# A change to a kernel

A Trainium2 kernel in raw Bass. Each change is traced through the code before it is run; then its result is given, and at the end why.

## The inputs

From the reference program:

~~~python
D_MODEL = 1024
BATCH = 1
SEQ = 1024
DEPTH = 1
CHUNK = 64
N_MEM = 256
DN_HEADS = 4
DN_HEAD_DIM = 128
DN_WIDTH = DN_HEADS * DN_HEAD_DIM
CONV_K = 4
POOL_GROUPS = 4
POOL_WINDOWS = (2, 4, 8, 16)
POOL_WIDTH = D_MODEL // 2
POOL_GROUP_DIM = POOL_WIDTH // POOL_GROUPS
D_FF = 2816
XA_HEADS = 4
XA_HEAD_DIM = D_MODEL // XA_HEADS
LN_EPS = 1e-5
RMS_EPS = 1e-6
L2_EPS = 1e-6
ALPHA = (2.0 * DEPTH) ** 0.25
BETA_INIT = (8.0 * DEPTH) ** -0.25
OFF_QKV = 3 * DN_WIDTH
OFF_Z = OFF_QKV + DN_WIDTH
OFF_A = OFF_Z + DN_HEADS
OFF_B = OFF_A + DN_HEADS
OFF_POOL = OFF_B + POOL_WIDTH
OFF_GDN = OFF_POOL + D_MODEL
IN_COLS = OFF_GDN + D_MODEL
IN_SPLITS = (OFF_QKV, OFF_Z, OFF_A, OFF_B, OFF_POOL, OFF_GDN)
kernel_name = "hybrid_deltanet_pool_macaron_deepnorm"
~~~

The reference program's inputs, by name, type and shape:

~~~text
x: float32 [1, 1024, 1024]
mem: float32 [1, 256, 1024]
ffn1_w_gate: float32 [1, 1024, 2816]
ffn1_w_up: float32 [1, 1024, 2816]
ffn1_w_down: float32 [1, 2816, 1024]
ln1_g: float32 [1, 1024]
ln1_b: float32 [1, 1024]
w_in: float32 [1, 1024, 4616]
conv_w: float32 [1, 4, 1536]
a_log: float32 [1, 4]
dt_bias: float32 [1, 4]
dn_norm_w: float32 [1, 128]
w_dn_branch: float32 [1, 512, 1024]
pool_w: float32 [1, 4, 128, 128]
pool_scale: float32 [1, 512]
w_pool_branch: float32 [1, 512, 1024]
w_mix_out: float32 [1, 1024, 1024]
ln2_g: float32 [1, 1024]
ln2_b: float32 [1, 1024]
mem_ln_g: float32 [1, 1024]
mem_ln_b: float32 [1, 1024]
xa_wq: float32 [1, 1024, 1024]
xa_wk: float32 [1, 1024, 1024]
xa_wv: float32 [1, 1024, 1024]
xa_wo: float32 [1, 1024, 1024]
ln3_g: float32 [1, 1024]
ln3_b: float32 [1, 1024]
ffn2_w_gate: float32 [1, 1024, 2816]
ffn2_w_up: float32 [1, 1024, 2816]
ffn2_w_down: float32 [1, 2816, 1024]
ln4_g: float32 [1, 1024]
ln4_b: float32 [1, 1024]
~~~

## The kernel

This version passes the check below. Parts that the changes do not touch are left out, as marked.

~~~python
from contextlib import ExitStack
import numpy as np
import concourse.bass as bass
from concourse import mybir
P = 128
SEQ = 1024
D = 1024
KD = D // P
NT = SEQ // P
HALF = 512
D_FF = 2816
PAIRS = D_FF // (2 * P)
N_MEM = 256
MT = N_MEM // P
HEADS = 4
HD = 128
XD = 256
QKV = 3 * HEADS * HD
CONV_K = 4
GROUPS = 4
# ... lines 21 to 24 left out
ALPHA = 2.0 ** 0.25
# ... lines 26 to 39 left out
AX = mybir.AxisListType
# ... lines 41 to 44 left out
S_GATE = S_Z + 2
S_MIX = S_GATE + NT
S_XA = S_MIX + 4
S_FFN2 = S_XA + 4
S_END = S_FFN2 + 2 * PAIRS
# ... lines 50 to 53 left out
U_MIX = U_Z + 4
U_XA = U_MIX + 16
U_FFN2 = U_XA + 16
U_END = U_FFN2 + 4 * PAIRS
Q_MEM, Q_X = 0, 2 * MT
# ... lines 59 to 65 stand in the diff
Q_LN3 = Q_XA + 16 * 4
Q_FFN2 = Q_LN3 + 2 * NT
D_FFN1, D_MIX = 0, PAIRS
D_XA = D_MIX + 4
D_FFN2 = D_XA + 4
LAG = 3
REGION = {"ln1": Q_FFN1 + 16 * (PAIRS - 1), "ln2": Q_MIX + 16 * 3, "ln3": Q_XA + 16 * 3,
# ... lines 73 to 75 left out
    return REGION[name] + 2 * t + 2 * behind + n
def turned_tile(name, t, g):
    if name in ("mem", "x"):
# ... lines 79 to 84 stand in the diff
N_MASKS = M_LEV + LEVELS
def host_masks():
    i = np.arange(P)[:, None]
    j = np.arange(P)[None, :]
    m = np.zeros((P, N_MASKS, P), np.float32)
    m[:, M_ID] = i == j
# ... lines 91 to 104 left out
def build(nc, a):
    with ExitStack() as ctx:
        base = 16512
        place = {}
        def at(name, shape, dtype, where=None, offset=0):
            nonlocal base
            size = int(np.prod(shape[1:])) * 4
            if where is None:
                address = base
                base += (size + 31) // 32 * 32
            else:
                address = place[where] + offset
            place[name] = address
            return nc.alloc_sbuf_tensor_at(name, shape, dtype, offset=address)
        X = at("X", [P, NT, D], F32)
        XTh = at("XTh", [P, KD, SEQ], F32R)
        XTl = at("XTl", [P, KD, SEQ], F32R)
        GUraw = at("GUraw", [P, KD, 256], F32)
        GUh = at("GUh", [P, 2, KD, 256], F32R)
        GUl = at("GUl", [P, 2, KD, 256], F32R)
# ... lines 125 to 127 left out
        HTh = at("HTh", [P, 2, SEQ], F32R)
        HTl = at("HTl", [P, 2, SEQ], F32R)
        SIG = at("SIG", [P, 2, HALF], F32)
        H32 = at("H32", [P, 2, HALF], F32)
        PTh = at("PTh", [P, 2, HALF], F32R)
        PTl = at("PTl", [P, 2, HALF], F32R)
        LNG = at("LNG", [P, D], F32)
        LNB = at("LNB", [P, D], F32)
        MASK = at("MASK", [P, N_MASKS, P], F32)
# ... lines 137 to 142 left out
        PSCALE = at("PSCALE", [P, GROUPS], F32)
        DNW = at("DNW", [P, 1], F32)
        HPAR = at("HPAR", [P, 2, HEADS], F32)
        G_G, G_CUM, G_ECUM, G_ETAIL, G_ELAST, G_BETA, G_NBE = range(7)
        GT = at("GT", [P, NT, 7, HEADS], F32)
        GTN = [at("GTN0", [P, 7, HEADS], F32), at("GTN1", [P, 7, HEADS], F32)]
# ... lines 149 to 154 left out
        PR = at("PR", [P, 4, N_MEM], F32, "SIG")
        NEGMAX = at("NEGMAX", [P, 8], F32, "H32")
# ... lines 157 to 165 left out
        RAWP = at("RAWP", [P, 2, HALO + SEQ], F32, "DWraw")
        RAW = at("RAW", [P, 2, HALO + SEQ], F32, "DWraw", FRAMES)
        POOLW = at("POOLW", [P, GROUPS, P], F32, "DWraw", 2 * FRAMES)
        CACC = at("CACC", [P, 2, 2, HALF], F32, "HTh")
        WSUM = [at("WSUM0", [P, HALO + SEQ], F32, "DWraw", 2 * FRAMES + GROUPS * P * 4),
                at("WSUM1", [P, HALO + SEQ], F32, "HTl")]
        COUT = at("COUT", [P, 2, 2, HALF], F32, "SIG")
        MIXED = at("MIXED", [P, GROUPS, SEQ], F32, "PTh")
        ABRAW = at("ABRAW", [P, KD, 8], F32, "PTh")
        ABh = at("ABh", [P, KD, 8], F32R, "PTh", 256)
        ABl = at("ABl", [P, KD, 8], F32R, "PTh", 512)
        ABT = at("ABT", [P, NT, 8], F32, "PTh", 768)
# ... lines 178 to 183 stand in the diff
        GOUT = at("GOUT", [P, 4, HALF], F32, "SIG")
        spots = [place["DWraw"] + i * 2048 for i in range(20)] + [place["PTh"] + i * 2048 for i in range(8)]
        def delta(name, spot, count=1):
# ... lines 187 to 191 left out
        L, LT, T = delta("L", 3), delta("LT", 4), delta("T", 5)
        SQ, SQ2 = delta("SQ", 6), delta("SQ2", 7)
        E1, E2 = delta("E1", 6), delta("E2", 7)
        MM = [delta("MM0", 8), delta("MM1", 9)]
        two = lambda name, spot: [delta(name + str(i), spot + i) for i in range(2)]
        KT, QT, KDEC, VB, TT = two("KT", 10), two("QT", 12), two("KDEC", 14), two("VB", 16), two("TT", 18)
        ATT = two("ATT", 20)
        R, VN, QS, O, ST, ZS = (delta(x, 22 + i) for i, x in enumerate(("R", "VN", "QS", "O", "ST", "ZS")))
        OSQ, ON = R, QS
        PS = ctx.enter_context(nc.psum_tensor("PS", [P, 8, 512], F32))
        ident = MASK[:, M_ID, :]
# ... lines 203 to 206 left out
        x_scratch = nc.dram_tensor("x_scratch", [P, NT, D], F32, kind="Internal").ap()
# ... lines 208 to 214 left out
        def sem(name):
            if name not in sems:
                sems[name] = ctx.enter_context(nc.semaphore(name))
            return sems[name]
        gu_in, gu_hi, gu_lo = sem("gu_in"), sem("gu_hi"), sem("gu_lo")
        dw_in, dw_hi, dw_lo = sem("dw_in"), sem("dw_hi"), sem("dw_lo")
        unit_ready, unit_read = sem("unit_ready"), sem("unit_read")
        tile_ready, tile_read = sem("tile_ready"), sem("tile_read")
# ... lines 223 to 238 left out
        gate_in = [sem("gate_in0"), sem("gate_in1")]
        gated_b = sem("gated_b")
        kvh_in, kvh_used = sem("kvh_in"), sem("kvh_used")
        q_hi, q_lo, o_hi, o_lo = sem("q_hi"), sem("q_lo"), sem("o_hi"), sem("o_lo")
        s_ready, s_read, neg_max = sem("s_ready"), sem("s_read"), sem("neg_max")
        r_inv, p_norm = sem("r_inv"), sem("p_norm")
        pt_ready, pt_hi, pt_lo = sem("pt_ready"), sem("pt_hi"), sem("pt_lo")
        out_stored = sem("out_stored")
        x_spilled, x_back = sem("x_spilled"), sem("x_back")
        gp_ready, gp_read, gate_out = sem("gp_ready"), sem("gp_read"), sem("gate_out")
        gate_stored = [sem(f"gate_stored{i}") for i in range(4)]
        feat_hi, feat_lo, scan_lo = sem("feat_hi"), sem("feat_lo"), sem("scan_lo")
# ... lines 251 to 255 left out
        def _(sp):
# ... lines 257 to 316 left out
            sp.dma_start(x_scratch, X[:, :, :]).then_inc(x_spilled, 16)
# ... lines 318 to 333 left out
            sp.wait_ge(tile_read, Q_MIX + 4)
# ... lines 335 to 345 left out
                load_z_tile(n + 1)
            load_branch(S_MIX, 0)
            next_qkv_tile(NT - 1)
# ... lines 349 to 360 stand in the diff
                sp.wait_ge(gated_b, j * 8 + u + 1)
                sp.dma_start(GATE[:, u % 2, :, :], gate_v[:, :, j * 4 + 2 * s + c, h * HALF:(h + 1) * HALF])\
                    .then_inc(gate_in[u % 2], 16)
            for j in range(2):
                for s in range(2):
                    load_dw(D_MIX + 2 * j + s, wmo, (2 * j + s) * 256)
# ... lines 367 to 372 stand in the diff
                        load_cols(S_XA + s, rows(a["xa_wq"]), s * 256)
            load_ln("ln2", a["ln2_g"], a["ln2_b"])
            sp.wait_ge(ln_done, LN_BASE["ln2"] + NT)
            wo = a["xa_wo"][0]
            wg, wu = rows(a["ffn2_w_gate"]), rows(a["ffn2_w_up"])
            for s in range(4):
                sp.wait_ge(kvh_used, s + 1)
                for b in range(2):
                    sp.wait_ge(kv_stored[b], 16 * 5)
                sp.dma_start(KV[:, :, :, :, :].bitcast(F32), kv_scratch[s].rearrange("p v h (c n) -> p v h c n", c=2))\
                    .then_inc(kvh_in, 16)
# ... lines 384 to 388 left out
            sp.wait_ge(kvh_used, 5)
# ... lines 390 to 392 left out
            for t in range(NT):
                sp.wait_ge(ln_done, LN_BASE["ln4"] + t + 1)
                sp.dma_start(out_v[:, t, :], X[:, t, :]).then_inc(out_stored, 16)
            sp.wait_ge(out_stored, 16 * NT)
        @block.tensor
        def _(pe):
            mm = nc.tensor.matmul
            def split_product(out, terms):
                for i, (lh, ll, rh, rl) in enumerate(terms):
                    mm(out, lh, rh, start=(i == 0), stop=False)
                    mm(out, lh, rl, start=False, stop=False)
                    last = mm(out, ll, rh, start=False, stop=(i == len(terms) - 1))
                return last
            def unit(u, par, products):
                pe.wait_ge(unit_read, u + 1)
                for m, (terms, width) in enumerate(products):
                    last = split_product(PS[:, 2 * par + m, 0:width], terms)
                last.then_inc(unit_ready, 1)
            def feature_terms(s, m, h, ks=range(KD)):
                t = slice(h * HALF, (h + 1) * HALF)
                c = slice(m * P, (m + 1) * P)
                return [(GUh[:, s, k, c], GUl[:, s, k, c], XTh[:, k, t], XTl[:, k, t]) for k in ks]
            def slot_ready(n):
                pe.wait_ge(gu_lo, n + 2)
            def down_tile(t, n, q):
                tok, cs = slice(t * P, (t + 1) * P), slice(n * 512, (n + 1) * 512)
                split_product(PS[:, 4 + q % 4, :], [(HTh[:, c, tok], HTl[:, c, tok], DWh[:, c, cs], DWl[:, c, cs])
                                                    for c in range(2)]).then_inc(tile_ready, 1)
            def down(m, q0, qp, ready):
                pe.wait_ge(dw_lo, m + 2)
                for t in range(NT):
                    if t % 4 == 0:
                        ready(t // 4)
                    for n in range(2):
                        pe.wait_ge(tile_read, q0 + 2 * t + n + 1)
                        down_tile(t, n, qp + 2 * t + n)
# ... lines 429 to 447 left out
            def down_and_norm(m, name, ready, slot=None, u=None):
                pe.wait_ge(dw_lo, m + 2)
                for i in range(NT if slot is None else NT + LAG):
                    if i < NT:
                        if i % 4 == 0:
                            ready(i // 4)
                        for n in range(2):
                            q = sum_tile(name, i, n)
                            pe.wait_ge(tile_read, q + 1)
                            down_tile(i, n, q)
                    else:
                        if i == NT:
                            slot_ready(slot)
                            turned(name, 3)
                            pe.wait_ge(unit_read, u + 1)
                        first_unit(slot % 2, (i - NT) * 12, 12)
                    if slot is not None and i >= LAG:
                        pe.wait_ge(ln_done, LN_BASE[name] + i - LAG + 1)
                        transposes(name, i - LAG, X)
                if slot is not None:
                    first_unit(slot % 2, LAG * 12, 48 - LAG * 12)
                    turned(name, NT - 1)
            def ffn(s0, u0, d0, q0, h0, first_done, name, slot, u):
# ... lines 471 to 477 left out
                def pair(j, first=False):
                    units(j, first)
                    down(d0 + j, q0 + 16 * j, q0, lambda h: pe.wait_ge(h_lo, h0 + 4 * j + 3 + h + 2))
# ... lines 481 to 491 left out
            for s in range(8):
                pe.wait_ge(kw_lo, s + 1)
                if s < 4:
                    unit(s, s % 2, [([(GUh[:, s % 2, k, m * P:(m + 1) * P], GUl[:, s % 2, k, m * P:(m + 1) * P],
                                       MTh[:, k, :], MTl[:, k, :]) for k in range(KD)], N_MEM)
                                    for m in range(2)])
                else:
                    unit(s, s % 2, [([(MTh[:, k, m * P:(m + 1) * P], MTl[:, k, m * P:(m + 1) * P],
                                       GUh[:, s % 2, k, :], GUl[:, s % 2, k, :]) for k in range(KD)], XD)
                                    for m in range(2)])
                for t in X_AFTER.get(s, ()):
                    pe.wait_ge(x_in[t // 4], 16)
                    transposes("x", t, X)
            turned("x", NT - 1)
# ... lines 506 to 517 stand in the diff
                unit(U_P + 2 + h, h, [(feature_terms(1, m, h), HALF) for m in range(2)])
            pe.wait_ge(ab_done, 1)
            g = GT[:, :, G_G, :]
            mm(PS[:, 4, 0:NT * HEADS], MASK[:, M_UP, :], g, start=True, stop=True)
            mm(PS[:, 5, 0:NT * HEADS], MASK[:, M_ONE, :], g, start=True, stop=True).then_inc(sem("cum_ready"), 1)
            def project(n, first_u, count):
                with pe.Fori(0, count) as j:
                    for s in range(2):
                        slot_ready(n + 2 * j + s)
                        for h in range(2):
                            unit(first_u + 4 * j + 2 * s + h, h, [(feature_terms(s, m, h), HALF) for m in range(2)])
# ... lines 529 to 531 left out
            for g in range(GROUPS):
                pe.wait_ge(pooled, g + 1)
                for h in range(2):
                    q = Q_POOL + 2 * g + h
                    pe.wait_ge(tile_read, q + 1)
                    mm(PS[:, 4 + q % 4, :], POOLW[:, g, :], MIXED[:, g, h * HALF:(h + 1) * HALF],
                       start=True, stop=True).then_inc(tile_ready, 1)
            project(S_Z, U_Z, 1)
            def flip(bank, src, name):
                for h in range(HEADS):
                    last = nc.tensor.transpose(PS[:, bank, h * P:(h + 1) * P], src(h), ident)
                last.then_inc(sem(name), 1)
            def product(bank, lhsT, rhs, name):
                for h in range(HEADS):
                    last = mm(PS[:, bank, h * P:(h + 1) * P], lhsT(h), rhs(h), start=True, stop=True)
                last.then_inc(sem(name), 1)
            of = lambda t: (lambda h: t[:, h, :])
            def delta_step(n, m, par, scan, prep):
                new = 1 - par
                done = [0]
                def fill(count):
# ... lines 553 to 556 left out
                    for i in range(done[0], done[0] + count):
                        g, k3 = i // 24, i % 24
                        k, part = k3 // 3, k3 % 3
# ... lines 560 to 565 left out
                        ins = mm(PS[:, g % 2, :], w, x, start=(k3 == 0), stop=(k3 == 23))
# ... lines 567 to 618 left out
                if prep:
                    of_prep("lowT")
                    of_prep("att")
                    for lv in range(LEVELS):
# ... lines 623 to 627 left out
                        for h in range(HEADS):
                            last = mm(PS[:, 4, h * 64:(h + 1) * 64], LT[:, h, :], even(T[:, h, :]),
                                      start=True, stop=True)
                        last.then_inc(sem("lev_m_ps"), 1)
# ... lines 632 to 635 left out
                        for h in range(HEADS):
                            last = mm(PS[:, 5, h * 64:(h + 1) * 64], MM[lv % 2][:, h, :],
                                      odd(TT[new][:, h, :]), start=True, stop=True)
                        last.then_inc(sem("lev_pT"), 1)
# ... lines 640 to 645 left out
            pe.wait_ge(unit_read, U_MIX + 2)
            pe.wait_ge(tile_read, Q_MIX + 4)
# ... lines 648 to 655 left out
            for s in range(4):
                slot_ready(S_MIX + s)
                for c in range(2):
                    for h in range(2):
# ... lines 660 to 669 stand in the diff
                if s < 3:
# ... lines 671 to 710 stand in the diff
            op = nc.scalar.activation
            def split_gu(n, par):
                act.wait_ge(gu_in, n * 32 + 32)
                op(GUh[:, par, :, :], GUraw[:, :, :], ACT.Copy).then_inc(gu_hi, 1)
            def split_dw(m, q):
                act.wait_ge(dw_in, m * 32 + 32)
                act.wait_ge(tile_ready, q)
                op(DWh[:, :, :], DWraw[:, :, :], ACT.Copy).then_inc(dw_hi, 1)
            def unit_wait(u):
                act.wait_ge(unit_ready, u + 1)
            def transposed_hi(name, t, dst):
                for g in range(2):
                    q = turned_tile(name, t, g)
                    act.wait_ge(tile_ready, q + 1)
                    op(dst[:, 4 * g:4 * g + 4, t * P:(t + 1) * P],
                       PS[:, 4 + q % 4, :].rearrange("p (k t) -> p k t", k=4), ACT.Copy).then_inc(xt_hi, 1)
            def normalise(name, t, x):
                act.wait_ge(ln_scaled, LN_BASE[name] + t + 1)
                act.wait_ge(ln_rstd, LN_BASE[name] + t + 1)
                op(x[:, t, :], x[:, t, :], ACT.Copy, scale=RSTD[:, t:t + 1]).then_inc(ln_hat, 1)
            def layer_norm(name):
                last = name == "ln4"
# ... lines 733 to 846 left out
            def delta_step(n, m, par, scan, prep):
# ... lines 848 to 864 left out
                if scan:
                    of_scan("q_state")
                    for h in range(HEADS):
                        last = op(QS[:, h, :], PS[:, 7, h * P:(h + 1) * P], ACT.Copy,
                                  scale=GTN[par][:, G_ECUM, h:h + 1])
                    last.then_inc(sem("q_state_dec"), 1)
                    of_scan("v_new_ps")
                    copy(VN, 6, "v_new")
                if prep:
                    of_prep("dif_pos")
                    op(E1[:, :, :], E1[:, :, :], ACT.Exp, scale=-1.0).then_inc(sem("decay"), 1)
                    of_prep("dif_neg")
                    op(E2[:, :, :], E2[:, :, :], ACT.Exp).then_inc(sem("decayT"), 1)
# ... lines 878 to 882 left out
                    split_gu(S_GATE + 1 + m, par)
# ... lines 884 to 888 left out
                    for lv in range(LEVELS - 1):
                        act.wait_ge(sem("inv_ps"), m * (LEVELS - 1) + lv + 1)
                        copy(T, 2, "inv")
                        if lv == 2:
# ... lines 893 to 899 stand in the diff
                act.wait_ge(stored[b], 16 * 9)
            delta_step(None, 0, 1, False, True)
            with act.Fori(0, 3) as j:
# ... lines 903 to 905 left out
            delta_step(NT - 1, None, 1, True, False)
            act.wait_ge(sem("oT"), NT)
            for h in range(2):
# ... lines 909 to 914 stand in the diff
                    u = U_MIX + 4 * s + i
                    unit_wait(u)
                    act.wait_ge(sem("merged"), 4 * s + i + 1)
                    op(HTh[:, i // 2, i % 2 * HALF:(i % 2 + 1) * HALF], H32[:, i % 2, :], ACT.Copy)\
# ... lines 919 to 952 stand in the diff
            layer_norm("ln4")
        @block.gpsimd
        def _(pool):
            tt = nc.gpsimd.tensor_tensor
            def split_gu(n, par):
                pool.wait_ge(gu_hi, n + 1)
                tt(GUl[:, par, :, :], GUraw[:, :, :], GUh[:, par, :, :].bitcast(F32), ALU.subtract)\
                    .then_inc(gu_lo, 1)
            def split_dw(m):
                pool.wait_ge(dw_hi, m + 1)
                tt(DWl[:, :, :], DWraw[:, :, :], DWh[:, :, :].bitcast(F32), ALU.subtract).then_inc(dw_lo, 1)
            def split_half(v, i):
                pool.wait_ge(h_hi, v + 1)
                to = (slice(None), i // 2, slice(i % 2 * HALF, (i % 2 + 1) * HALF))
                tt(HTl[to], H32[:, i % 2, :], HTh[to].bitcast(F32), ALU.subtract).then_inc(h_lo, 1)
# ... lines 968 to 970 left out
            def add_beta(name, t, x):
                pool.wait_ge(ln_hat, LN_BASE[name] + t + 1)
                tt(x[:, t, :], x[:, t, :], LNB[:, :], ALU.add).then_inc(ln_done, 1)
# ... lines 974 to 1017 left out
            def delta_step(n, m, par, scan, prep):
# ... lines 1019 to 1025 left out
                if prep:
# ... lines 1027 to 1030 left out
                    tt(VB[new][:, :, :], V0[:, :, :], over(G_BETA), ALU.mult).then_inc(sem("v_beta"), 1)
                    of_prep("decay")
                    tt(E1[:, :, :], E1[:, :, :], mask(M_LOW), ALU.mult).then_inc(sem("decay_low"), 1)
                    of_prep("decay_low")
                    tt(E1[:, :, :], E1[:, :, :], over(G_BETA), ALU.mult).then_inc(sem("decay_beta"), 1)
                if scan:
                    of_scan("rms_arg")
                    tt(RNO[:, :], SSO[:, 1, :], COUNT[:, HALO:HALO + HEADS], ALU.pow).then_inc(sem("rms_inv"), 1)
                if prep:
                    of_prep("decayT")
                    tt(E2[:, :, :], E2[:, :, :], mask(M_UP), ALU.mult).then_inc(sem("decayT_up"), 1)
                    of_prep("k_unit")
                    tt(KDEC[new][:, :, :], KN[:, :, :], over(G_ETAIL), ALU.mult).then_inc(sem("k_dec"), 1)
                    for lv in range(LEVELS):
                        if lv >= 2:
                            pool.wait_ge(sem("lev_pT"), m * LEVELS + lv - 1)
                        tt(MM[lv % 2][:, :, :], mask(M_ID), mask(M_ID), ALU.subtract).then_inc(sem("mm_zero"), 1)
# ... lines 1048 to 1058 stand in the diff
                    delta_step(2 * j + r, 2 * j + r + 1, r, True, True)
            delta_step(NT - 2, NT - 1, 0, True, True)
            delta_step(NT - 1, None, 1, True, False)
            for s in range(4):
                split_dw(D_MIX + s)
                for i in range(4):
                    v = 4 * s + i
                    pool.wait_ge(gated_b, v + 3)
                    tt(H32[:, i % 2, :], H32[:, i % 2, :], SIG[:, i % 2, :], ALU.add).then_inc(sem("merged"), 1)
                    split_half(H_MIX + v, i)
# ... lines 1069 to 1076 stand in the diff
        @block.vector
        def _(dve):
            v = nc.vector
            steps = [0]
            def chain(ins):
                steps[0] += 1
                ins.then_inc(small_step, 1)
                dve.wait_ge(small_step, steps[0])
            def stats(name, t, x, between):
                b = LN_BASE[name] + t
                for i in range(2):
                    if x is X:
                        dve.wait_ge(tile_read, sum_tile(name, t, i) + 5)
# ... lines 1090 to 1095 left out
                v.tensor_scalar(VE[:, t:t + 1], MV[:, t, 1:2], LN_EPS, None, ALU.add).then_inc(ln_var, 1)
# ... lines 1097 to 1100 left out
            def transposed_lo(name, t, g, dst_h, dst_l):
                q = turned_tile(name, t, g)
                dve.wait_ge(xt_hi, XT_BASE[name] + 2 * t + g + 1)
                to = (slice(None), slice(4 * g, 4 * g + 4), slice(t * P, (t + 1) * P))
                v.tensor_tensor(dst_l[to], PS[:, 4 + q % 4, :].rearrange("p (k t) -> p k t", k=4),
                                dst_h[to].bitcast(F32), ALU.subtract).then_inc(tile_read, 1)
            def add_and_norm(name):
                last = name == "ln4"
# ... lines 1109 to 1123 left out
            def residual_add(q0, qp, first=False):
                i = 0
                for t in range(NT):
                    for n in range(2):
                        dve.wait_ge(tile_ready, q0 + i + 1)
                        c = slice(n * 512, (n + 1) * 512)
                        if first:
                            ins = v.scalar_tensor_tensor(X[:, t, c], X[:, t, c], ALPHA, PS[:, 4 + (qp + i) % 4, :],
                                                         ALU.mult, ALU.add)
                        else:
                            ins = v.tensor_tensor(X[:, t, c], X[:, t, c], PS[:, 4 + (qp + i) % 4, :], ALU.add)
                        ins.then_inc(tile_read, 1)
                        i += 1
            def ffn(u0, q0, h0, name):
                def units(j):
                    for i in range(4):
                        dve.wait_ge(act_out, j * 4 + (h0 if h0 == 0 else 4 * PAIRS) + i + 1)
                        dve.wait_ge(h_lo, j * 4 + h0 + i + 1)
                        v.scalar_tensor_tensor(H32[:, i % 2, :], SIG[:, i % 2, :], 0.5,
                                               PS[:, 2 * (i % 2) + 1, :], ALU.mult, ALU.mult)\
                            .then_inc(unit_read, 1)
                units(0)
                residual_add(q0, q0, True)
                with dve.Fori(1, PAIRS - 1) as j:
                    units(j)
                    residual_add(q0 + 16 * j, q0)
                units(PAIRS - 1)
                add_and_norm(name)
            dve.sem_inc(unit_read, 2)
            dve.sem_inc(tile_read, 4)
            dve.sem_inc(kv_stored[0], 16)
            dve.sem_inc(kv_stored[1], 16)
            dve.sem_inc(stored[0], 16)
            dve.sem_inc(stored[1], 16)
            dve.sem_inc(conv_done, 1)
# ... lines 1159 to 1166 stand in the diff
            def split_kv_weights(n):
                dve.wait_ge(kw_hi, n + 1)
                v.tensor_tensor(GUl[:, n % 2, :, :], KW[n % 4][:, :, :], GUh[:, n % 2, :, :].bitcast(F32),
                                ALU.subtract).then_inc(kw_lo, 1)
            for t in range(MT):
# ... lines 1172 to 1174 left out
            for s in range(8):
# ... lines 1176 to 1179 left out
                v.tensor_tensor(r(1), PS[:, 2 * (s % 2):2 * (s % 2) + 2, 0:256], r(0).bitcast(F32),
                                ALU.subtract).then_inc(kv_lo, 1)
                dve.wait_ge(kv_lo, s + 1)
                dve.sem_inc(unit_read, 1)
                for t in X_AFTER.get(s, ()):
                    for g in range(2):
# ... lines 1186 to 1195 stand in the diff
            dve.wait_ge(sem("ab_sum"), 1)
            chain(v.tensor_scalar(AB3[:, :, :], AB1[:, :, :], 0.0, None, ALU.max))
            dve.wait_ge(sem("ab_ln"), 1)
            chain(v.tensor_tensor(AB3[:, :, :], AB3[:, :, :], AB2[:, :, :], ALU.add))
            dve.wait_ge(sem("a_exp"), 1)
            v.scalar_tensor_tensor(GT[:, :, G_G, :], AB3[:, :, :], -1.0,
                                   AB4[:, :].unsqueeze(1).broadcast_to([P, NT, HEADS]), ALU.mult, ALU.mult)\
                .then_inc(ab_done, 1)
            def pool_group(g):
                if g % 2 == 0:
                    dve.wait_ge(unit_read, U_P + g + 2 + 2)
# ... lines 1207 to 1239 left out
            with dve.Fori(0, 3) as j:
                for s in range(2):
                    for h in range(2):
# ... lines 1243 to 1245 left out
                        for k in range(CONV_K):
                            if k:
                                dve.wait_ge(tap, w * (2 * CONV_K - 2) + 2 * k)
                            for c in range(2):
                                src = RAW[:, c, HALO - CONV_K + 1 + k + h * HALF:HALO - CONV_K + 1 + k + (h + 1) * HALF]
                                wt = CONVW[:, bass.ds(4 * j + 2 * s + c, 1), k]
                                if k == 0:
                                    ins = v.tensor_scalar(CACC[:, h, c, :], src, wt, None, ALU.mult)
# ... lines 1254 to 1261 left out
            def delta_step(n, m, par, scan, prep):
# ... lines 1263 to 1306 left out
                if scan:
                    of_scan("kv_outer")
                    for h in range(HEADS):
                        ins = v.scalar_tensor_tensor(ST[:, h, :], ST[:, h, :], GTN[par][:, G_ELAST, h:h + 1],
# ... lines 1311 to 1341 left out
                if prep:
                    for lv in range(LEVELS):
# ... lines 1344 to 1348 left out
                        for h in range(HEADS):
                            ins = v.tensor_tensor(half(MM[lv % 2][:, h:h + 1, :], 0).squeeze(1), ps(4)[:, h],
                                                  half(mask(M_LEV + lv)[:, 0:1, :], 0).squeeze(1), ALU.mult)
                        ins.then_inc(sem("lev_m"), 1)
                        dve.wait_ge(sem("lev_pT"), m * LEVELS + lv + 1)
                        for h in range(HEADS):
                            to = half(TT[new][:, h:h + 1, :], 1).squeeze(1)
                            ins = v.tensor_tensor(to, to, ps(5)[:, h], ALU.subtract)
                        ins.then_inc(sem("invT"), 1)
            delta_step(None, 0, 1, False, True)
            with dve.Fori(0, 3) as j:
                for r in range(2):
# ... lines 1361 to 1366 stand in the diff
                    dve.wait_ge(feat_hi, i + 1)
                    to = (slice(None), slice(k, k + 2), slice(h * HALF, (h + 1) * HALF))
                    v.tensor_tensor(XTl[to], FEAT[to], XTh[to].bitcast(F32), ALU.subtract).then_inc(scan_lo, 1)
            for s in range(4):
                for i in range(4):
                    w = 4 * s + i
                    dve.wait_ge(unit_ready, U_MIX + w + 1)
                    dve.wait_ge(gate_in[i % 2], 16 * (w // 2 + 1))
                    dve.wait_ge(h_lo, H_MIX + w + 1)
                    v.tensor_tensor(H32[:, i % 2, :], GATE[:, i % 2, 0, :], PS[:, 2 * (i % 2), :], ALU.mult)
                    v.tensor_tensor(SIG[:, i % 2, :], GATE[:, i % 2, 1, :], PS[:, 2 * (i % 2) + 1, :], ALU.mult)\
                        .then_inc(gated_b, 1)
                    dve.wait_ge(gated_b, w + 3)
                    dve.sem_inc(unit_read, 1)
                if s == 0:
                    dve.wait_ge(x_back, 16)
# ... lines 1383 to 1423 stand in the diff
        "dt_bias", "dn_norm_w", "w_dn_branch", "pool_w", "pool_scale", "w_pool_branch", "w_mix_out", "ln2_g",
        "ln2_b", "mem_ln_g", "mem_ln_b", "xa_wq", "xa_wk", "xa_wv", "xa_wo", "ln3_g", "ln3_b",
        "ffn2_w_gate", "ffn2_w_up", "ffn2_w_down", "ln4_g", "ln4_b"]
def kernel(**inputs):
# ... lines 1428 to 1433 left out
    given["pool_scale"] = np.ascontiguousarray(given["pool_scale"].reshape(GROUPS, P).T)
# ... lines 1435 to 1444 left out
~~~

## The check

Each version is built for the chip and then run in the instruction-level simulator with its race detector on. The run must end, and the outputs must be finite and agree with the reference within bounds. A version can fail by a data race, a semaphore race, a deadlock, NaN or inf, wrong values, a read of memory that it has not written, or a refusal by the build. The simulator fills memory that was never written with NaN and refuses most reads of bytes that still belong to an earlier tile.

## Change 1, to the kernel above

~~~diff
--- before.py
+++ after.py
@@ -59,7 +59,7 @@
 Q_FFN1 = Q_X + 2 * NT
 Q_LN1 = Q_FFN1 + 16 * PAIRS
 Q_AB = Q_LN1 + 2 * NT
-Q_POOL = Q_AB + 1
+Q_POOL = Q_AB + 3
 Q_MIX = Q_POOL + 2 * GROUPS
 Q_LN2 = Q_MIX + 16 * 4
 Q_XA = Q_LN2 + 2 * NT
@@ -79,6 +79,14 @@
         return (Q_MEM if name == "mem" else Q_X) + 2 * t + g
     return REGION[name] + 2 * min(NT, t + LAG + 1) + 2 * t + g
 X_AFTER = {3: (0, 1, 2, 3), 4: (4,), 5: (5,), 6: (6, 7)}
+HEAD_ORDER = [("queries", 0), ("more", 0), ("scores", 0), ("more", 1), ("scores", 1), ("more", 2), ("turn", 0),
+              ("scores", 2), ("more", 3), ("queries", 1), ("turn", 1), ("scores", 3), ("turn", 2),
+              ("scores", 4), ("turn", 3), ("scores", 5), ("output", 0), ("turn", 4), ("scores", 6), ("turn", 5),
+              ("sum", 0), ("scores", 7), ("sum", 1), ("turn", 6), ("sum", 2), ("sum", 3), ("turn", 7),
+              ("sum", 4), ("sum", 5), ("output", 1)] + [("sum", i) for i in range(6, 16)]
+def head_order(s):
+    return [(kind, i) for kind, i in HEAD_ORDER
+            if not (s == HEADS - 1 and kind == "sum")]
 H_FFN1, H_MIX = 0, 4 * PAIRS
 H_FFN2 = H_MIX + 16
 M_ID, M_UP, M_ONE, M_LOW, M_NEG1, M_LEV = 0, 1, 2, 3, 4, 5
@@ -178,6 +186,7 @@
         AB1 = at("AB1", [P, NT, HEADS], F32, "PTh", 1024)
         AB2 = at("AB2", [P, NT, HEADS], F32, "PTh", 1152)
         AB3 = at("AB3", [P, NT, HEADS], F32, "PTh", 1280)
+        ABROWS = at("ABROWS", [2 * HEADS, SEQ], F32, "PTl")
         AB4 = at("AB4", [P, HEADS], F32, "PTh", 1408)
         GATE = at("GATE", [P, 2, 2, HALF], F32, "PTh")
         FEAT = at("FEAT", [P, KD, SEQ], F32, "X")
@@ -349,12 +358,9 @@
             sp.wait_ge(sem("oT"), NT - 1)
             load_z_tile(NT - 1)
             load_branch(S_MIX + 1, 256)
-            sp.wait_ge(feat_lo, 4)
-            sp.wait_ge(scan_lo, 4)
-            sp.wait_ge(x_spilled, 16)
-            sp.dma_start(X[:, :, :], x_scratch).then_inc(x_back, 16)
             for i in range(4):
                 sp.wait_ge(gate_stored[i], 16 * (NT + 1))
+            sp.wait_ge(sem("rms_arg"), NT)
             wmo = a["w_mix_out"][0]
             def load_gate(j, s, c, h):
                 u = 4 * s + 2 * c + h
@@ -367,6 +373,11 @@
                     for c in range(2):
                         for h in range(2):
                             load_gate(j, s, c, h)
+                        if j == 0 and s == 0 and c == 0:
+                            sp.wait_ge(feat_lo, 2)
+                            sp.wait_ge(scan_lo, 6)
+                            sp.wait_ge(x_spilled, 16)
+                            sp.dma_start(X[:, :, :], x_scratch).then_inc(x_back, 16)
                     if j == 0:
                         load_branch(S_MIX + 2 + s, (2 + s) * 256)
                     else:
@@ -506,12 +517,18 @@
             ffn(S_FFN1, U_FFN1, D_FFN1, Q_FFN1, H_FFN1, False, "ln1", S_P, U_P)
             unit(U_P + 1, 1, [(feature_terms(0, m, 1), HALF) for m in range(2)])
             pe.wait_ge(ab_split, 2)
-            pe.wait_ge(tile_read, Q_AB + 1)
+            for h in range(2):
+                q = Q_AB + h
+                pe.wait_ge(tile_read, q + 1)
+                split_product(PS[0:2 * HEADS, 4 + q % 4, :],
+                              [(ABh[:, k, :], ABl[:, k, :], XTh[:, k, h * HALF:(h + 1) * HALF],
+                                XTl[:, k, h * HALF:(h + 1) * HALF]) for k in range(KD)]).then_inc(tile_ready, 1)
+            pe.wait_ge(sem("ab_rows"), 2)
+            q = Q_AB + 2
+            pe.wait_ge(tile_read, q + 1)
             for t in range(NT):
-                tok = slice(t * P, (t + 1) * P)
-                last = split_product(PS[:, 4 + Q_AB % 4, 8 * t:8 * t + 8],
-                                     [(XTh[:, k, tok], XTl[:, k, tok], ABh[:, k, :], ABl[:, k, :])
-                                      for k in range(KD)])
+                last = nc.tensor.transpose(PS[:, 4 + q % 4, 8 * t:8 * t + 8], ABROWS[:, t * P:(t + 1) * P],
+                                           MASK[0:2 * HEADS, M_ID, 0:2 * HEADS])
             last.then_inc(tile_ready, 1)
             slot_ready(S_P + 1)
             for h in range(2):
@@ -660,10 +677,11 @@
                         i = 2 * c + h
                         pe.wait_ge(unit_read, U_MIX + 4 * s + i + 1)
                         if s == 0 and c == 0:
-                            pe.wait_ge(feat_lo, 4)
+                            pe.wait_ge(feat_lo, 2)
+                            pe.wait_ge(scan_lo, 2)
                         split_product(PS[:, 2 * h + 1, :], feature_terms(s % 2, c, h, range(4, 8)))
                         if s == 0 and c == 0:
-                            pe.wait_ge(scan_lo, 2 * h + 2)
+                            pe.wait_ge(scan_lo, 2 * h + 4)
                         split_product(PS[:, 2 * h, :], feature_terms(s % 2, c, h, range(0, 4)))\
                             .then_inc(unit_ready, 1)
                 ready = lambda h: pe.wait_ge(h_lo, H_MIX + 4 * s + 3 + h + 2)
@@ -671,40 +689,55 @@
                     down(D_MIX + s, Q_MIX + 16 * s, Q_MIX, ready)
                 else:
                     down_and_norm(D_MIX + s, "ln2", ready, S_XA, U_XA)
-            for s in range(4):
-                slot_ready(S_XA + s)
-                for h in range(1 if s == 0 else 0, 2):
-                    unit(U_XA + 4 * s + h, h, [(feature_terms(s % 2, m, h), HALF) for m in range(2)])
-                pe.wait_ge(kvh_in, 16 * (s + 1))
-                pe.wait_ge(tile_read, Q_XA + 16 * s + 4)
-                for i in range(NT + 2):
-                    if i < NT:
+            for s in range(HEADS):
+                for kind, i in head_order(s):
+                    tok = slice(i * P, (i + 1) * P)
+                    if kind == "queries" and i == 0 and s > 0:
+                        slot_ready(S_XA + s)
+                        unit(U_XA + 4 * s, 0, [(feature_terms(s % 2, m, 0), HALF) for m in range(2)])
+                    elif kind == "more":
+                        if i == 0:
+                            pe.wait_ge(unit_read, U_XA + 4 * s + 2)
+                        c, ks = slice(i // 2 * P, (i // 2 + 1) * P), range(i % 2 * 4, i % 2 * 4 + 4)
+                        for k in ks:
+                            for part in range(3):
+                                ins = mm(PS[:, 2 + i // 2, :], (GUh, GUh, GUl)[part][:, s % 2, k, c],
+                                         (XTh, XTl, XTh)[part][:, k, HALF:], start=(k == 0 and part == 0),
+                                         stop=(k == KD - 1 and part == 2))
+                        if i == 3:
+                            ins.then_inc(unit_ready, 1)
+                    elif kind == "scores":
+                        if i == 0:
+                            pe.wait_ge(kvh_in, 16 * (s + 1))
                         if i % 4 == 0:
                             pe.wait_ge(q_lo, 2 * s + i // 4 + 1)
                         pe.wait_ge(s_read, 8 * s + i + 1)
-                        tok = slice(i * P, (i + 1) * P)
-                        split_product(PS[:, 4 + i % 2, 0:N_MEM],
+                        split_product(PS[:, 4, 0:N_MEM],
                                       [(HTh[:, c, tok], HTl[:, c, tok], KV[:, 0, 0, c, :], KV[:, 0, 1, c, :])
                                        for c in range(2)]).then_inc(s_ready, 1)
-                    if i >= 2:
-                        t = i - 2
-                        pe.wait_ge(p_norm, 8 * s + t + 1)
-                        pe.wait_ge(pt_lo, 8 * s + t + 1)
+                    elif kind == "turn":
+                        pe.wait_ge(p_norm, 8 * s + i + 1)
+                        pe.wait_ge(pt_lo, 8 * s + i + 1)
                         for m in range(MT):
-                            last = nc.tensor.transpose(PS[:, 6 + t % 2, m * P:(m + 1) * P],
-                                                       PR[:, t % 4, m * P:(m + 1) * P], ident)
+                            last = nc.tensor.transpose(PS[:, 5, m * P:(m + 1) * P],
+                                                       PR[:, i % 4, m * P:(m + 1) * P], ident)
                         last.then_inc(pt_ready, 1)
-                    if i in (NT // 2 + 1, NT + 1):
-                        h = i // (NT + 1)
-                        pe.wait_ge(pt_lo, 8 * s + 4 * h + 4 + 2)
-                        unit(U_XA + 4 * s + 2 + h, h,
+                    elif kind == "output":
+                        pe.wait_ge(pt_lo, 8 * s + 4 * i + 4 + 1)
+                        unit(U_XA + 4 * s + 2 + i, i,
                              [([(KV[:, 1, 0, m, c * P:(c + 1) * P], KV[:, 1, 1, m, c * P:(c + 1) * P],
                                  PTh[:, m, :], PTl[:, m, :]) for m in range(MT)], HALF) for c in range(2)])
-                ready = lambda h: pe.wait_ge(o_lo, 2 * s + h + 1)
-                if s < 3:
-                    down(D_XA + s, Q_XA + 16 * s, Q_XA, ready)
-                else:
-                    down_and_norm(D_XA + s, "ln3", ready, S_FFN2, U_FFN2)
+                    elif kind == "sum":
+                        if i == 0:
+                            pe.wait_ge(dw_lo, D_XA + s + 2)
+                        if i % 8 == 0:
+                            pe.wait_ge(o_lo, 2 * s + i // 8 + 1)
+                        q = Q_XA + 16 * s + i
+                        pe.wait_ge(tile_read, q + 3)
+                        down_tile(i // 2, i % 2, 2 + q % 2)
+            pe.wait_ge(tile_read, Q_XA + 16 * 3 + 4)
+            pe.wait_ge(pt_lo, 8 * HEADS + 1)
+            down_and_norm(D_XA + 3, "ln3", lambda h: pe.wait_ge(o_lo, 2 * 3 + h + 1), S_FFN2, U_FFN2)
             ffn(S_FFN2, U_FFN2, D_FFN2, Q_FFN2, H_FFN2, True, "ln4", None, None)
         @block.scalar
         def _(act):
@@ -893,7 +926,6 @@
                             gate(2)
                     gate(3)
                 else:
-                    split_gu(S_MIX + 1, 1)
                     for g in range(GROUPS):
                         op(XTh[:, 4 + g, :], FEAT[:, 4 + g, :], ACT.Copy).then_inc(feat_hi, 1)
             for b in range(2):
@@ -909,6 +941,7 @@
                 for k in range(0, 4, 2):
                     to = (slice(None), slice(k, k + 2), slice(h * HALF, (h + 1) * HALF))
                     op(XTh[to], FEAT[to], ACT.Copy).then_inc(feat_hi, 1)
+            split_gu(S_MIX + 1, 1)
             for s in range(4):
                 split_dw(D_MIX + s, Q_MIX + 16 * s)
                 for i in range(4):
@@ -919,34 +952,28 @@
                         .then_inc(h_hi, 1)
                 split_gu(S_MIX + 2 + s, s % 2)
             layer_norm("ln2")
-            for s in range(4):
-                for h in range(2):
-                    unit_wait(U_XA + 4 * s + h)
-                    if s:
-                        act.wait_ge(tile_ready, Q_XA + 16 * s)
-                    op(HTh[:, :, h * HALF:(h + 1) * HALF], PS[:, 2 * h:2 * h + 2, :], ACT.Copy,
-                       scale=XD ** -0.5).then_inc(q_hi, 1)
-                split_gu(S_XA + 2 + s, s % 2)
+            for s in range(HEADS):
                 split_dw(D_XA + s, Q_XA + 16 * s)
-                for i in range(NT + 2):
-                    if i < NT:
+                for kind, i in head_order(s):
+                    if kind == "queries":
+                        unit_wait(U_XA + 4 * s + i)
+                        op(HTh[:, :, i * HALF:(i + 1) * HALF], PS[:, 2 * i:2 * i + 2, :], ACT.Copy,
+                           scale=XD ** -0.5).then_inc(q_hi, 1)
+                    elif kind == "scores":
                         act.wait_ge(neg_max, 8 * s + i + 1)
                         if 8 * s + i >= 4:
                             act.wait_ge(pt_ready, 8 * s + i - 3)
-                        op(PR[:, i % 4, :], PS[:, 4 + i % 2, 0:N_MEM], ACT.Exp, bias=NEGMAX[:, i:i + 1],
+                        op(PR[:, i % 4, :], PS[:, 4, 0:N_MEM], ACT.Exp, bias=NEGMAX[:, i:i + 1],
                            accum_out=RSUM[:, i:i + 1]).then_inc(s_read, 1)
-                    if i >= 2:
-                        t = i - 2
-                        act.wait_ge(pt_ready, 8 * s + t + 1)
-                        if t % 4 == 0 and 2 * s + t // 4 >= 1:
-                            act.wait_ge(unit_ready, U_XA + 4 * s + 3 if t else U_XA + 4 * s)
-                        op(PTh[:, :, t % 4 * P:(t % 4 + 1) * P],
-                           PS[:, 6 + t % 2, 0:N_MEM].rearrange("p (m t) -> p m t", m=MT), ACT.Copy)\
-                            .then_inc(pt_hi, 1)
-                    if i in (NT // 2 + 1, NT + 1):
-                        h = i // (NT + 1)
-                        unit_wait(U_XA + 4 * s + 2 + h)
-                        op(HTh[:, :, h * HALF:(h + 1) * HALF], PS[:, 2 * h:2 * h + 2, :], ACT.Copy)\
+                    elif kind == "turn":
+                        act.wait_ge(pt_ready, 8 * s + i + 1)
+                        op(PTh[:, :, i % 4 * P:(i % 4 + 1) * P],
+                           PS[:, 5, 0:N_MEM].rearrange("p (m t) -> p m t", m=MT), ACT.Copy).then_inc(pt_hi, 1)
+                    elif kind == "output":
+                        if i == 0:
+                            split_gu(S_XA + 2 + s, s % 2)
+                        unit_wait(U_XA + 4 * s + 2 + i)
+                        op(HTh[:, :, i * HALF:(i + 1) * HALF], PS[:, 2 * i:2 * i + 2, :], ACT.Copy)\
                             .then_inc(o_hi, 1)
             layer_norm("ln3")
             ffn(S_FFN2, U_FFN2, D_FFN2, Q_FFN2, H_FFN2, True)
@@ -1048,11 +1075,11 @@
                         if lv == 1:
                             split_gu(S_GATE + 1 + m, par)
                 else:
-                    split_gu(S_MIX + 1, 1)
-                    for g in range(GROUPS):
+                    for g in range(2):
                         pool.wait_ge(feat_hi, g + 1)
                         tt(XTl[:, 4 + g, :], FEAT[:, 4 + g, :], XTh[:, 4 + g, :].bitcast(F32), ALU.subtract)\
                             .then_inc(feat_lo, 1)
+                    split_gu(S_MIX + 1, 1)
             delta_step(None, 0, 1, False, True)
             with pool.Fori(0, 3) as j:
                 for r in range(2):
@@ -1069,8 +1096,8 @@
                 split_gu(S_MIX + 2 + s, s % 2)
             layer_norm("ln2")
             for s in range(4):
+                split_dw(D_XA + s)
                 split_gu(S_XA + 2 + s, s % 2)
-                split_dw(D_XA + s)
             layer_norm("ln3")
             ffn(S_FFN2, D_FFN2, H_FFN2, True)
             layer_norm("ln4")
@@ -1159,8 +1186,8 @@
             dve.sem_inc(cout_done, 2)
             dve.sem_inc(gated_b, 2)
             dve.sem_inc(kvh_used, 1)
-            dve.sem_inc(s_read, 2)
-            dve.sem_inc(pt_lo, 2)
+            dve.sem_inc(s_read, 1)
+            dve.sem_inc(pt_lo, 1)
             dve.wait_ge(mem_in, 16)
             for t in range(MT):
                 stats("mem", t, MEMX, lambda g: None)
@@ -1186,10 +1213,18 @@
                         transposed_lo("x", t, g, XTh, XTl)
             ffn(U_FFN1, Q_FFN1, H_FFN1, "ln1")
             dve.wait_ge(const_in, 16 * 5)
-            dve.wait_ge(tile_ready, Q_AB + 1)
-            v.tensor_copy(ABT[:, :, :], PS[:, 4 + Q_AB % 4, 0:8 * NT].rearrange("p (t c) -> p t c", t=NT))\
+            for h in range(2):
+                q = Q_AB + h
+                dve.wait_ge(tile_ready, q + 1)
+                v.tensor_copy(ABROWS[:, h * HALF:(h + 1) * HALF], PS[0:2 * HEADS, 4 + q % 4, :])\
+                    .then_inc(tile_read, 1)
+                dve.wait_ge(tile_read, q + 5)
+                dve.sem_inc(sem("ab_rows"), 1)
+            q = Q_AB + 2
+            dve.wait_ge(tile_ready, q + 1)
+            v.tensor_copy(ABT[:, :, :], PS[:, 4 + q % 4, 0:8 * NT].rearrange("p (t c) -> p t c", t=NT))\
                 .then_inc(tile_read, 1)
-            dve.wait_ge(tile_read, Q_AB + 5)
+            dve.wait_ge(tile_read, q + 5)
             v.tensor_tensor(AB1[:, :, :], ABT[:, :, 0:HEADS],
                             HPAR[:, 0, :].unsqueeze(1).broadcast_to([P, NT, HEADS]), ALU.add)\
                 .then_inc(sem("ab_sum"), 1)
@@ -1361,6 +1396,10 @@
                     delta_step(2 * j + r, 2 * j + r + 1, r, True, True)
             delta_step(NT - 2, NT - 1, 0, True, True)
             delta_step(NT - 1, None, 1, True, False)
+            for g in range(2, GROUPS):
+                dve.wait_ge(feat_hi, g + 1)
+                v.tensor_tensor(XTl[:, 4 + g, :], FEAT[:, 4 + g, :], XTh[:, 4 + g, :].bitcast(F32), ALU.subtract)\
+                    .then_inc(scan_lo, 1)
             for h in range(2):
                 for k in range(0, 4, 2):
                     i = 4 + 2 * h + k // 2
@@ -1383,41 +1422,45 @@
                 if s < 3:
                     residual_add(Q_MIX + 16 * s, Q_MIX, s == 0)
             add_and_norm("ln2")
-            for s in range(4):
-                for h in range(2):
-                    dve.wait_ge(q_hi, 2 * s + h + 1)
-                    to = (slice(None), slice(None), slice(h * HALF, (h + 1) * HALF))
-                    v.scalar_tensor_tensor(HTl[to], PS[:, 2 * h:2 * h + 2, :], XD ** -0.5, HTh[to].bitcast(F32),
-                                           ALU.mult, ALU.subtract).then_inc(q_lo, 1)
-                    dve.wait_ge(q_lo, 2 * s + h + 1)
-                    dve.sem_inc(unit_read, 1)
-                for i in range(NT + 2):
-                    if i < NT:
+            def rest_of(s, i, hi, lo, scale):
+                dve.wait_ge(hi, 2 * s + i + 1)
+                to = (slice(None), slice(None), slice(i * HALF, (i + 1) * HALF))
+                v.scalar_tensor_tensor(HTl[to], PS[:, 2 * i:2 * i + 2, :], scale, HTh[to].bitcast(F32),
+                                       ALU.mult, ALU.subtract).then_inc(lo, 1)
+                dve.wait_ge(lo, 2 * s + i + 1)
+                dve.sem_inc(unit_read, 1)
+            for s in range(HEADS):
+                for kind, i in head_order(s):
+                    if kind == "queries":
+                        rest_of(s, i, q_hi, q_lo, XD ** -0.5)
+                    elif kind == "scores":
                         dve.wait_ge(s_ready, 8 * s + i + 1)
-                        v.tensor_reduce(NEGMAX[:, i:i + 1], PS[:, 4 + i % 2, 0:N_MEM], AX.X, ALU.max, negate=True)\
+                        v.tensor_reduce(NEGMAX[:, i:i + 1], PS[:, 4, 0:N_MEM], AX.X, ALU.max, negate=True)\
                             .then_inc(neg_max, 1)
-                        dve.wait_ge(s_read, 8 * s + i + 3)
+                        dve.wait_ge(s_read, 8 * s + i + 2)
                         v.reciprocal(RINV[:, i:i + 1], RSUM[:, i:i + 1]).then_inc(r_inv, 1)
                         dve.wait_ge(r_inv, 8 * s + i + 1)
                         v.tensor_scalar(PR[:, i % 4, :], PR[:, i % 4, :], RINV[:, i:i + 1], None, ALU.mult)\
                             .then_inc(p_norm, 1)
-                    if i >= 2:
-                        t = i - 2
-                        dve.wait_ge(pt_hi, 8 * s + t + 1)
-                        to = (slice(None), slice(None), slice(t % 4 * P, (t % 4 + 1) * P))
-                        v.tensor_tensor(PTl[to], PS[:, 6 + t % 2, 0:N_MEM].rearrange("p (m t) -> p m t", m=MT),
+                    elif kind == "turn":
+                        dve.wait_ge(pt_hi, 8 * s + i + 1)
+                        to = (slice(None), slice(None), slice(i % 4 * P, (i % 4 + 1) * P))
+                        v.tensor_tensor(PTl[to], PS[:, 5, 0:N_MEM].rearrange("p (m t) -> p m t", m=MT),
                                         PTh[to].bitcast(F32), ALU.subtract).then_inc(pt_lo, 1)
-                    if i in (NT // 2 + 1, NT + 1):
-                        h = i // (NT + 1)
-                        dve.wait_ge(o_hi, 2 * s + h + 1)
-                        to = (slice(None), slice(None), slice(h * HALF, (h + 1) * HALF))
-                        v.tensor_tensor(HTl[to], PS[:, 2 * h:2 * h + 2, :], HTh[to].bitcast(F32), ALU.subtract)\
-                            .then_inc(o_lo, 1)
-                        dve.wait_ge(o_lo, 2 * s + h + 1)
-                        dve.sem_inc(unit_read, 1)
-                dve.sem_inc(kvh_used, 1)
-                if s < 3:
-                    residual_add(Q_XA + 16 * s, Q_XA, s == 0)
+                    elif kind == "output":
+                        rest_of(s, i, o_hi, o_lo, 1.0)
+                        if i == 1:
+                            dve.sem_inc(kvh_used, 1)
+                    elif kind == "sum":
+                        q = Q_XA + 16 * s + i
+                        dve.wait_ge(tile_ready, q + 1)
+                        to = X[:, i // 2, i % 2 * 512:(i % 2 + 1) * 512]
+                        sums = PS[:, 6 + q % 2, :]
+                        if s == 0:
+                            ins = v.scalar_tensor_tensor(to, to, ALPHA, sums, ALU.mult, ALU.add)
+                        else:
+                            ins = v.tensor_tensor(to, to, sums, ALU.add)
+                        ins.then_inc(tile_read, 1)
             add_and_norm("ln3")
             ffn(U_FFN2, Q_FFN2, H_FFN2, "ln4")
 _INS = ["x", "mem", "ffn1_w_gate", "ffn1_w_up", "ffn1_w_down", "ln1_g", "ln1_b", "w_in", "conv_w", "a_log",
~~~

### Trace

1. Hunks in order.
- `Q_POOL = Q_AB + 3`: every later tile number rises by 2.
- `HEAD_ORDER`, `head_order`: one list for PE, ACT and DVE.
- `ABROWS` [8, 1024] F32 at PTl.
- SP: the `x_back` load moves behind two gate loads; `rms_arg` is waited for instead.
- PE: the ab product becomes two row tiles plus eight transposes.
- PE mix: new `feat_lo`/`scan_lo` counts.
- PE attention rewritten: queries banks 0-3, scores 4, turns 5, sums 6-7.
- ACT: `split_gu(S_MIX + 1, 1)` later, attention by the list.
- Pool: two `feat_lo` parts instead of four; `split_dw` before `split_gu`.
- DVE: seeds of `s_read` and `pt_lo` become 1, row copies, two more `scan_lo` parts, attention by the list.

2. Tile numbers. Q_X=4, Q_FFN1=20, Q_LN1=196, Q_AB=212, Q_POOL=215, Q_MIX=223, Q_LN2=287, Q_XA=303, Q_LN3=367, Q_FFN2=383. `tile_read` starts at 4. PE at q=212 waits for 213, so tile 208 is read and bank 4 is free. DVE's copy brings it to 217, which is `q + 5`. q=213 works likewise in bank 5. The transposes at q=214 wait for 215: tile 210, bank 6. The counts agree.

3. Are the row operands legal? lhsT is `ABh[:, k, :]` [128, 8], the moving operand is [128, 512], and the output is `PS[0:8, bank, :]`, one full bank. The transpose takes `ABROWS` [8, 128] with an [8, 8] identity and gives [128, 8], fp32 throughout. The eight outputs share a bank, but nothing accumulates there, so clearing the bits does no harm, as the Trainium skill's PSUM page says of packed transposes. The values land in `8*t:8*t+8`, as `ABT` reads them.

4. `ABROWS` is 4096 bytes, exactly PTl. Does anything share it? `MIXED` covers PTh, PTl and 8 KiB more, but `pool_group` comes after DVE waits for `tile_ready` 215, by which time the transposes have finished. DVE writes both halves before `ab_rows` reaches 2, and PE waits for 2. ABRAW to AB4 lie in PTh.

5. The cumulative sums use banks 4 and 5 after `ab_done`; tiles 212 and 213 are read by then. The pool tiles now start in bank 7, then reach bank 4 at q=216 (g=0, h=1), earlier than before. The printed waits before them are `pooled` 1 and `tile_read` `q + 1`. In the earlier version q=213 took bank 5 behind the same printed waits. The reader of bank 4 is in left-out lines, so this part stays open, with no printed line against it.

6. The X reload overwrites FEAT. Its readers are ACT's eight `feat_hi` parts, Pool's two parts and DVE's six. DVE's parts wait for `feat_hi` 3, 4, 5..8; so `scan_lo` 6 together with `feat_lo` 2 covers them all. Gate loads u=0 and u=1 need `gated_b` 1 and 2, and the seed is 2. u=2 follows the reload, which needs only DVE's scan parts, all before DVE's first gate. There is no cycle.

7. PE at s=0, c=0: `feat_lo` 2 and `scan_lo` 2 cover XTl[4..7]; `scan_lo` 4 (h=0) and 6 (h=1) cover XTl[0..3] of each half. DVE issues g=2, 3, then h=0, then h=1, matching.

8. Can the early gate load hit live data? GATE is 8 KiB at PTh: spots 20-23, namely ATT0, ATT1, R/OSQ and VN. `load_dw` hits spots 0-3, of which the one named in print, L, belongs to prep. The guard is `rms_arg` NT=8, once per scan step. OSQ must be consumed to form it, and ATT before O. Whether the last `kv_outer` read of VN precedes `rms_arg` depends on left-out lines; DVE's printed `of_scan("kv_outer")` stands before a left-out block. No printed line shows a fault.

9. `split_gu(S_MIX + 1, 1)` in ACT follows the last scan copies. Pool reaches its own after two feat parts, past its `rms_inv`, so ACT's wait for `oT` NT is not held back by it. PE needs slot S_MIX+1 only at s=1.

10. Banks 4 and 5 at the start of attention: PE drops `tile_read Q_XA + 4`. Could scores 0 overwrite a turned ln2 tile? It waits for `q_lo` 1, which DVE raises after `add_and_norm("ln2")`, after all its reads. Closed by that wait. The sums: q=303 goes to `4 + (2 + 1) % 4` = 7, and DVE reads `6 + q % 2` = 7. `tile_read >= q + 3` means tile q-2 is read, right for two banks.

11. "more": i=0,1 give c=0 with k 0-3, 4-7 in bank 2; i=2,3 give c=1 in bank 3. Start at k=0 part 0, stop at k=7 part 2. Scores between them use bank 4, so no open group is cleared. `unit_read` U+4s+2 leaves units through 4s-1 read, so the previous output 1 in banks 2-3 is free.

12. Scores: PE waits for `s_read` 8s+i+1 with seed 1, so exp i-1 is done, and exp follows the reduce through `neg_max`. DVE waits for 8s+i+2, exp i itself. PR[i%4] waits for `pt_ready` 8s+i-3, turn i-4: scores 4 follow turn 0, scores 7 follow turn 3; the next head's scores 0 need turn 4 of the last. All stand earlier in the list.

13. Turns: `pt_lo` 8s+i+1 frees bank 5. ACT dropped its `unit_ready` wait before rewriting PTh. Turn 4's transposes come behind output 0 on PE, and the Trainium skill's TensorE page says matmuls complete in program order, so `pt_ready` proves PTh was read. Turn 0 of the next head stands behind output 1 likewise.

14. HTh: output 0 overwrites half 0 after unit U+2, issued after scores 0-5; output 1 comes after scores 7. The next head's queries 0 follow `split_dw(D_XA + s, Q_XA + 16 * s)`, which waits for all sums of the last head. The removed explicit wait is covered. Sums 0-7 need `o_lo` 2s+1, sum 8 needs 2s+2, and output 1 precedes it.

15. GU: ACT splits slot S_XA+2+s after queries 1, hence after PE's last read of that parity. Pool's order, dw then gu, matches ACT's. `kvh_used` rises after output 1, reaching 5 at the end.

16. s=3 drops the sums. PE waits for `tile_read` Q_XA+52 and `pt_lo` 33 (32+1), and the last turn implies the last exp, so banks 4-7 are free for `down_and_norm`. Apart from `kvh_in` and `gu_in`, which SP's loads raise, and `dw_lo` and `gu_lo`, which Pool raises, every list wait points to an earlier item or to an earlier step of its own item, so no cycle forms among the list's items.

17. Weighing: no printed line gives a fault. The riskiest new access is the early gate DMA over ATT/R/VN, guarded by `sp.wait_ge(sem("rms_arg"), NT)`, with the bank-4 reuse behind it. The forecast is a pass, with a data race as the remaining possibility.

Verdict before the run: it passes the check (chance of passing: 77 in 100).

### Result

The version passed the check.

## Why change 1 passed

A near version failed with a data race:

~~~text
RaceCondition: Single-core race (core 0)
WRITE(GATE_112) without proper synchronization with prior op READ(ATT1_142) which is PE instruction #6539, but this WRITE is only synchronized with PE instructions through #6522. The current op is SDMA packets on HWDGE queue of SP (qSPDynamicHW) engines 0,1,2,3,4,5,6,7,8,9,10,11,12,13,14,15 (#157 on engine 0).
Prior Instruction I-3995 :  PE Matmult wait:S[q_state_dec]>=8 out=[dt.float32@PS_set+3584:[[4096, 128], [1, 128]]] in=[dt.float32@VN_144_set:[[512, 128], [1, 128]], dt.float32@ATT1_142_set:[[512, 128], [1, 128]]] start_tensor_calc=True stop_tensor_calc=True tile_size=(128, 128) tile_position=(0, 0) 
[cut]
~~~

From that version to this one:

~~~diff
--- before.py
+++ after.py
@@ -361,4 +361,5 @@
             for i in range(4):
                 sp.wait_ge(gate_stored[i], 16 * (NT + 1))
+            sp.wait_ge(sem("rms_arg"), NT)
             wmo = a["w_mix_out"][0]
             def load_gate(j, s, c, h):
~~~

The place most easily broken is the first gate load. `GATE` is 8 KiB at `PTh`, so it lies over delta spots 20 to 23: `ATT0`, `ATT1`, `R`/`OSQ` and `VN`.

In the passing kernel SP waited for `scan_lo` 4 before any gate load. DVE raises `scan_lo` only after its last `delta_step`. The change puts that kind of wait, with the X reload, behind gate loads 0 and 1. `gated_b` starts at 2, so `sp.wait_ge(gated_b, j * 8 + u + 1)` holds back neither.

The near version, lacking only one line, raced. The write to `GATE_112` was ordered with PE only through #6522, which leaves out PE #6539, the reader of `ATT1_142` that the message names; that matmul also reads `VN_144`. That matmul writes at 3584, which is bank 7, and belongs to the last step, where `par` is 1.

`sp.wait_ge(sem("rms_arg"), NT)` repairs it. Going by the names, the RMS argument of the eighth scan step is formed from the output that this matmul makes, so the eighth count should come after the read. The increment of `rms_arg` and the order of `kv_outer`'s reads are in left-out lines; the simulator's pass shows them sufficient there. The deciding rule, that a write must be ordered after the earlier read of the same bytes, comes from the message. No chip run was made.

The trace in hindsight. The forecast was right. Step 8 decided it: GATE over spots 20 to 23, held by `rms_arg` at 8, exactly the near version's pair. Step 6 is false where it says the reload "needs only DVE's scan parts": SP also waits for `feat_lo` 2, raised by Pool, and `x_spilled` 16. There is still no cycle, since Pool's two parts come before its `split_gu`. Steps 5 and 8 rested on left-out lines. For the simulator, the pass settles both doubts: bank 4's reuse at q=216, and `VN`'s last read before the gate load.

To carry over. When a DMA load is moved ahead of a wait, check which reads of aliased bytes that wait ordered as a side effect, and find the semaphore that now covers the last of them; a seeded slot semaphore does not cover the first loads.
